# A change to a kernel

A Trainium2 kernel in Tile. Each change is traced through the code before it is run; then its result is given, and at the end why.

## The inputs

From the reference program:

~~~python
D_MODEL = 1024
BATCH = 1
SEQ = 1024
DEPTH = 1
ATTN_HEADS = 4
HEAD_DIM = 64
V_HEAD_DIM = 2 * HEAD_DIM
ATTN_WIDTH = ATTN_HEADS * V_HEAD_DIM
QK_WIDTH = ATTN_HEADS * 2 * HEAD_DIM
ROT_DIM = HEAD_DIM // 4
ROPE_THETA = 500000.0
Q_BLOCK = 128
LAMBDA_INIT_SCALE = 0.1
SSM_WIDTH = D_MODEL // 2
SSM_GROUP = 16
SSM_GROUPS = SSM_WIDTH // SSM_GROUP
SSM_STATE = 64
DT_MIN = 1e-3
DT_MAX = 1e-1
EPS = 1e-6
IN_SIZES = (QK_WIDTH, QK_WIDTH, ATTN_WIDTH, ATTN_WIDTH, SSM_WIDTH, SSM_WIDTH, D_MODEL, D_MODEL)
IN_WIDTH = sum(IN_SIZES)
IN_OFFSETS = tuple(int(o) for o in np.cumsum(IN_SIZES)[:-1])
kernel_name = "hybrid_diffattn_s5_encoder_block"
~~~

The reference program's inputs, by name, type and shape:

~~~text
x: float32 [1, 1024, 1024]
c: float32 [1, 1024]
positions: int32 [1, 1024]
w_ada: float32 [1, 1024, 3072]
b_ada: float32 [1, 3072]
g_pre: float32 [1, 1024]
w_in: float32 [1, 1024, 5120]
lam_qk: float32 [1, 4, 64]
g_subln: float32 [1, 128]
ssm_lam_re: float32 [1, 2, 32, 64]
ssm_lam_im: float32 [1, 2, 32, 64]
ssm_log_dt: float32 [1, 2, 32]
ssm_b_re: float32 [1, 2, 32, 64, 16]
ssm_b_im: float32 [1, 2, 32, 64, 16]
ssm_c_re: float32 [1, 2, 32, 16, 64]
ssm_c_im: float32 [1, 2, 32, 16, 64]
ssm_d: float32 [1, 512]
w_glu: float32 [1, 512, 512]
b_glu: float32 [1, 512]
w_up_attn: float32 [1, 512, 1024]
w_up_ssm: float32 [1, 512, 1024]
w_out: float32 [1, 1024, 1024]
g_final: float32 [1024]
~~~

## The kernel

This version passes the check below. Parts that the changes do not touch are left out, as marked.

~~~python
import math
from collections import deque
from contextlib import ExitStack
import concourse.bass as bass
import concourse.tile as tile
from concourse import mybir
from concourse._compat import with_exitstack
F32 = mybir.dt.float32
F32R = mybir.dt.float32r
I32 = mybir.dt.int32
AF = mybir.ActivationFunctionType
ALU = mybir.AluOpType
# ... lines 13 to 15 left out
P = 128
D = 1024
S = 1024
KD = D // P
T = 8
# ... lines 21 to 62 left out
):
    nc = tc.nc
    V, A, G, PE, SP = nc.vector, nc.scalar, nc.gpsimd, nc.tensor, nc.sync
# ... lines 66 to 71 left out
    def sub(o, a, b, e=None):
        tt(o, a, b, ALU.subtract, e)
    def ts(o, a, s1, s2, op0, op1=None, e=None):
        if op1 is None:
            (e or V).tensor_scalar(out=o, in0=a, scalar1=s1, scalar2=None, op0=op0)
        else:
            (e or V).tensor_scalar(out=o, in0=a, scalar1=s1, scalar2=s2, op0=op0, op1=op1)
    def stt(o, a, s, b, op0, op1):
        V.scalar_tensor_tensor(out=o, in0=a, scalar=s, in1=b, op0=op0, op1=op1)
    def act(o, i, f, **kw):
        A.activation(out=o, in_=i, func=f, **kw)
    def f32(ap):
        return ap.bitcast(F32)
    def split(hi, lo, src, lo_eng=None):
        act(hi, src, AF.Copy)
        sub(lo, src, f32(hi), lo_eng)
    pp = ctx.enter_context(tc.tile_pool(name="pp", bufs=1, side="left"))
    ps_mm = ctx.enter_context(tc.tile_pool(name="ps_mm", bufs=2, space=PSUM, side="left"))
    dr = ctx.enter_context(tc.tile_pool(name="dr", bufs=1, space=DRAM))
    cst = pp.tile([P, C_W], F32, name="cst")
    ident = cst[:, C_ID:C_ID + P]
    ones = pp.tile([P, 1], F32, name="ones")
    cols = pp.tile([P, 48], F32, name="cols")
    lamc = pp.tile([P, 1], F32, name="lamc")
    silc = pp.tile([P, KD], F32, name="silc")
    CC, CG, CB, CBG, CSUB = 0, 8, 16, 40, 44
    ud = dr.tile([512, S], F32, name="ud")
    yd = dr.tile([512, S], F32, name="yd")
    kd = dr.tile([8, P, 240], F32, name="kd")
    zsd = dr.tile([4, P, S], F32, name="zsd")
    gsd = dr.tile([8, P, S], F32, name="gsd")
    pad = dr.tile([8, P, S], F32, name="pad")
    ofd = dr.tile([4, P, S], F32, name="ofd")
    gad = dr.tile([8, P, S], F32, name="gad")
    zad = dr.tile([4, P, S], F32, name="zad")
    gd = dr.tile([1, D], F32, name="gd")
    w0 = w_in[0]
    OQ, OK, OV, OZA, OU, OZS, OGA, OGS = 0, 512, 1024, 1536, 2048, 2560, 3072, 4096
    GA1 = 3
    YF, YA, YB, YC, YL = 10.5, 2.6, 4.6, 2.8, 3.0
    NPE = (3, 4, 2, 1, 0, 0, 0, 1)
    WN = 16
    plan = []
    for b in range(4):
        plan.append((w0, OU + b * P, 8))
    for b in range(4):
        plan.append((w0, OZS + b * P, 8))
    for b in range(4):
        plan.append((w0, OZA + b * P, 8))
    for m in range(8):
        plan.append((w0, OGS + m * P, 8))
    for m in range(GA1):
        plan.append((w0, OGA + m * P, 8))
    for n in range(2):
        plan.append((w_glu[0], n * 2 * P, 4))
    for m in range(4):
        plan.append((w_up_ssm[0], m * 2 * P, 4))
    for o in (OQ, OK, OV):
        plan.append((w0, o, 8))
    for h in range(1, 4):
        for o in (OQ, OK, OV):
            plan.append((w0, o + h * P, 8))
    for m in range(GA1, 8):
        plan.append((w0, OGA + m * P, 8))
    for m in range(4):
        plan.append((w_up_attn[0], m * 2 * P, 4))
    w_state = {"load": 0, "split": 0, "get": 0, "eng": V}
    w_raw, w_hl = {}, {}
    def w_load(t=None):
        i = w_state["load"]
        if i >= len(plan):
            return
        src, c0, k = plan[i]
        n = 8 * P // k
        if t is None:
            t = pp.tile([P, 8 * P], F32, tag="wr", bufs=2, name="wr")
        SP.dma_start(out=t[:].rearrange("p (k n) -> p k n", k=k), in_=src[:, c0:c0 + n].rearrange("(k p) n -> p k n", p=P))
        w_raw[i] = t
        w_state["load"] += 1
    def w_split():
        i = w_state["split"]
        if i >= len(plan):
            return
# ... lines 155 to 161 stand in the diff
    def w_get(c0=None):
        i = w_state["get"]
        assert c0 is None or plan[i][1] == c0, (i, plan[i][1], c0)
        while w_state["load"] <= i:
            w_load()
        while w_state["split"] <= i:
            w_split()
        w_state["get"] += 1
        return w_hl.pop(i)
    def w_ahead():
        i = w_state["get"]
        while w_state["split"] <= min(i, len(plan) - 1):
            while w_state["load"] <= w_state["split"]:
                w_load()
            w_split()
        while w_state["load"] <= min(i + 1, len(plan) - 1):
            w_load()
    def unit(c0, K, rh, rl, evac, pool=None, w=None, off=0, ahead=True):
        wh, wl = w or w_get(c0)
        for hf in range(2):
            ps = (pool or ps_mm).tile([P, 512], F32, tag="mm", name="mm")
            sl = slice(hf * 512, hf * 512 + 512)
            n = 0
            for k in range(K):
                for a, r in ((wh, rh), (wh, rl), (wl, rh)):
                    PE.matmul(out=ps, lhsT=a[:, k, off:off + P], rhs=r[:, k, sl], start=(n == 0), stop=(n == 3 * K - 1))
                    n += 1
                if ahead and hf == 0 and k == 0:
                    w_ahead()
                yield 0.66
            evac(hf, sl, ps)
    def unit_pair(c0, rh, rl, evacs, pool=None):
        w = w_get(c0)
        for b in range(2):
            yield from unit(c0, 4, rh, rl, evacs[b], pool, w, b * P, b == 0)
    def run_all(g):
        for _ in g:
            pass
    def drive(main, fill):
        budget = 0.0
        for q in main:
            budget += q or 0.1
            while budget > 0:
                w = next(fill, None)
                if w is None:
                    budget = 0.0
                else:
                    budget -= w
    def chain(*gs):
        for g in gs:
            yield from g
    def rr_merge(*gs):
        gs = list(gs)
        while gs:
            for g in list(gs):
                if next(g, gs) is gs:
                    gs.remove(g)
                else:
                    yield 0.1
    def rsqrt_gen(pool, ss, n, scale, tg, res):
        v = pool.tile([P, n], F32, tag=tg + "v", name="rqv")
        i = pool.tile([P, n], I32, tag=tg + "i", name="nri")
        y = pool.tile([P, n], F32, tag=tg + "y", name="nry")
        t = pool.tile([P, n], F32, tag=tg + "t", name="nrt")
        res.append(y)
        ts(v, ss, scale, EPS, ALU.mult, ALU.add)
        yield
        ts(i, v[:].bitcast(I32), 1, None, ALU.logical_shift_right)
        yield
        ts(y[:].bitcast(I32), i, -1.0, float(0x5F3759DF), ALU.mult, ALU.add)
        yield
        for _ in range(3):
            mul(t, y, y)
            yield
            stt(t, t, -0.5, v, ALU.mult, ALU.mult)
            yield
            stt(y, t, 1.5, y, ALU.add, ALU.mult)
            yield
    def exp_precise(pool, dst, src, n, tg="ex"):
        xc = pool.tile([P, n], F32, tag=tg + "0", name="ex0")
# ... lines 242 to 308 left out
    def cmul(o_r, o_i, ar, ai, br, bi, t, e=None):
# ... lines 310 to 312 left out
        sub(o_r, o_r, t, e)
        mul(t, ai, br, e)
        add(o_i, o_i, t, e)
    def limit(g, n):
        for _ in range(n):
            if next(g, g) is g:
# ... lines 319 to 322 left out
    def startup():
# ... lines 324 to 326 left out
        xq = tc.alloc_tile_pool(name="xq", bufs=1, side="right")
# ... lines 328 to 343 left out
        def load_x(t):
            xt.append(xq.tile([P, D], F32, tag="x", bufs=T, name="x"))
            SP.dma_start(out=xt[t], in_=xv[t])
        def load_wa(k):
# ... lines 348 to 350 left out
            for a in range(2):
                SP.dma_start(out=w[:, :, a], in_=wav[:, :, a * D + k * P:a * D + k * P + P])
        SP.dma_start(out=cst, in_=cst_in)
# ... lines 354 to 374 left out
        for q in range(4):
            G.dma_start(out=dd[32 * q:32 * q + 32], in_=dv[q].partition_broadcast(32))
        G.dma_start(out=lq, in_=lam_qk[0].partition_broadcast(P))
# ... lines 378 to 388 left out
        def params_copy():
            pr_["pr"] = pr = sm("pr", 3)
            V.tensor_copy(out=pr, in_=pr_.pop("ps")[:, 0:96].rearrange("p (a g) -> p a g", a=3))
# ... lines 392 to 412 left out
        def csq(o_r, o_i, i_r, i_i, t):
# ... lines 414 to 417 left out
            sub(o_r, o_r, t)
            yield
        def grow(tab, n, m, t):
# ... lines 421 to 428 left out
            sub(o_r, o_r, t[0][:, 0:n])
            add(o_i, o_i, t[1][:, 0:n])
            yield
        def seed(tab, m):
            G.memset(tab[:, 0, 0], 1.0)
            G.memset(tab[:, 1, 0], 0.0)
# ... lines 435 to 438 left out
        def params_b():
            mag, sn, co, lr, li, den = (small[k] for k in ("mag", "sn", "co", "lr", "li", "den"))
            are, aim = sb("are"), sb("aim")
# ... lines 442 to 445 left out
            def coef():
# ... lines 447 to 455 left out
                sub(ci, ci, t1)
# ... lines 457 to 474 left out
            def e_pow():
                cur = (co, sn)
                t0 = sb("et0")
                for q in range(8):
# ... lines 479 to 481 left out
                    if q >= 2:
                        es.append(nxt)
                    if q == 1:
                        half.append(nxt)
# ... lines 486 to 507 left out
            def f_gen():
# ... lines 509 to 515 left out
                sub(fi, fi, t1)
# ... lines 517 to 521 left out
            mul(dd, dd, bc(cst[:, C_EYE:C_EYE + 16], 1, [P, 8, 16]), G)
            yield
        def put_tabs():
# ... lines 525 to 527 left out
            act(wt[0:64], small["wn"][0:64], AF.Copy)
            act(wt[64:P], small["wn"][64:P, :, ::-1, :], AF.Copy)
            yield 4.0
            for dst, nm in ((rb, "rbn"), (ra, "ran")):
                src = small[nm]
                act(dst[:, 0], src[:, 0], AF.Copy)
                act(dst[0:64, 1], src[0:64, 1], AF.Copy)
                act(dst[64:P, 1], src[64:P, 1], AF.Copy, scale=-1.0)
                yield 0.1
            tabs.update(wt=wt, rb=rb, ra=ra)
        def lam_gen():
# ... lines 539 to 547 left out
            sub(lamc, le[:, 1:2], le[:, 0:1])
# ... lines 549 to 553 left out
        def params_c():
# ... lines 555 to 557 left out
            for i, (bsrc, csrc) in enumerate(((b_re, c_re), (b_im, c_im))):
                SP.dma_start(out=bn[i], in_=bsrc[0].rearrange("d g p h -> g d (p h)"))
                for d in range(2):
                    SP.dma_start(out=cn[i][:, :, d, :], in_=csrc[0, d].rearrange("(t g) h p -> (g h) t p", t=4))
# ... lines 562 to 564 left out
            G.memset(bz, 0.0)
            yield 4.0
            for i in range(2):
# ... lines 568 to 571 left out
                act(bs[:, i], ps[:].rearrange("p (h g) -> p h g", h=16), AF.Copy)
# ... lines 573 to 576 left out
                act(bc_[:, i, :, :, 1], ps[:].rearrange("p (g h) -> p g h", h=16), AF.Copy)
# ... lines 578 to 580 left out
        def params_d():
# ... lines 582 to 592 left out
            for i in range(2):
                for d in range(2):
                    act(bz[64 * d:64 * d + 64, i, :, d, :], bb[64 * d:64 * d + 64, i].rearrange("p h g -> p g h"), AF.Copy,
# ... lines 596 to 621 left out
        def h_sc(k):
            ps = hps.pop(k)
# ... lines 624 to 658 left out
        def turn(t, k4):
# ... lines 660 to 667 left out
        def ev(t, k4, e):
            o, i = xnT[:, k4 * 4:k4 * 4 + 4, t * P:t * P + P], pss.pop((t, k4))[:].rearrange("p (k j) -> p k j", k=4)
            if e is V:
                V.tensor_copy(out=o, in_=i)
            else:
                act(o, i, AF.Copy)
# ... lines 674 to 677 left out
        def w_hi(i):
            wu[i] = [w_tile(i, "h")]
            act(wu[i][0], w_raw[i], AF.Copy)
        def w_lo(i):
            wu[i].append(w_tile(i, "l"))
            sub(wu[i][1], w_raw.pop(i), f32(wu[i][0]))
            if i < 3:
                w_state["split"] = w_state["get"] = max(i + 1, w_state["get"])
            else:
                w_hl[i] = tuple(t[:].rearrange("p (k n) -> p k n", k=8) for t in wu[i])
                w_state["split"] = i + 1
        hid = {}
        def h_hi(k, hf):
# ... lines 691 to 693 left out
            s, sl = hsc[k], slice(hf * 512, hf * 512 + 512)
# ... lines 695 to 699 left out
        def h_full(k):
            s = hsc.pop(k)
            act(xnT[:, k, :], xnT[:, k, :], AF.Identity, scale=s[:, 1:2], bias=s[:, 0:1])
        def h_lo(k):
            sub(hid["hl"][:, k, :], xnT[:, k, :], f32(hid["hh"][:, k, :]))
# ... lines 705 to 730 left out
        RG = [slice(0, 2), slice(2, 4), slice(4, 6), slice(6, 8)]
        ENG = {"V": V, "A": A}
        steps = {
            "q": sq, "i": silu_c, "a": lambda g: rs_act(RG[g]), "v": lambda g: run_all(rs_vec(RG[g])), "s": scale, "t": turn,
# ... lines 735 to 739 left out
        for s in START.split():
# ... lines 741 to 745 left out
        def u_evac(b):
            t = pp.tile([P, S], F32, tag="stg", bufs=2, name="uT")
            def f(hf, sl, ps):
                tv = t[:].rearrange("p (t j) -> p t j", t=T)[:, 4 - 4 * hf:8 - 4 * hf]
                act(tv[:, ::-1], ps[:].rearrange("p (t j) -> p t j", t=4), AF.Copy)
                if hf == 1:
                    SP.dma_start(out=ud[b * P:b * P + P, :], in_=t)
            return f
        for b in range(3):
            ev = u_evac(b)
            for hf in range(2):
                ev(hf, slice(hf * 512, hf * 512 + 512), upd[b, hf])
        st.release()
        def rest():
            w_state["eng"] = V
            sp2.append(tc.alloc_tile_pool(name="sp2", bufs=1, side="right"))
            s2p.append(tc.alloc_tile_pool(name="s2", bufs=1, side="right"))
            pc = params_c()
            yield next(pc)
# ... lines 765 to 770 left out
    def side_angles(rq):
        pi = rq.tile([P, T], I32, name="pi")
        pf = rq.tile([P, T], F32, name="pf")
        SP.dma_start(out=pi, in_=positions[0].rearrange("(j t) -> j t", t=T))
# ... lines 775 to 783 left out
    def ssm_main(t, ye):
# ... lines 785 to 789 left out
        def outer(o_r, o_i, br, bi, wr, wi, tmp):
            mul(o_r, br, wr)
            mul(tmp, bi, wi)
            sub(o_r, o_r, tmp)
# ... lines 794 to 796 left out
        def stage_a(i):
            g = slice(4 * i, 4 * i + 4)
# ... lines 799 to 806 left out
        def stage_rot(i):
            g = slice(4 * i, 4 * i + 4)
# ... lines 809 to 815 left out
        def stage_r(i):
# ... lines 817 to 819 left out
            act(rt, bc(r8[:, 4 * i:4 * i + 4], 2, [P, 4, P]), AF.Copy)
            G.memset(rt[0:64, :, 0:1], 0.0)
            G.memset(rt[64:P, :, P - 1:P], 0.0)
            for q in range(2):
                f = rr[:, q].rearrange("p g a b -> p g (a b)")
                act(f[:, :, 0:64][:, :, ::-1], f[:, :, 64:P], AF.Copy, scale=1.0 - 2.0 * q)
            d["rt"] = rt
        def stage_u(i):
            ut = hb.tile([P, 4, P], F32, tag="ut", bufs=2, name="ut")
            for q in range(4):
                r0 = (4 * i + q) * 16
                SP.dma_start(out=ut[:, q, :], in_=ud[r0:r0 + 16, :].rearrange("h (t j) -> t h j", t=T))
            st_[i]["ut"] = ut
        def stage_b(i):
# ... lines 834 to 836 left out
            for q in range(2):
# ... lines 838 to 840 left out
                act(gt[:, q], ps[:].rearrange("p (c q) -> p c q", c=4), AF.Copy)
            d.update(gt=gt)
        def stage_k(i):
# ... lines 844 to 853 left out
            act(kf[:, P:240], kp[:, 16:P], AF.Copy)
# ... lines 855 to 857 left out
            SP.dma_start(out=kd[i], in_=kf)
            m = hb.tile([P, 4, P], F32, tag="m", bufs=2, name="m")
            for c4 in range(4):
                src = kd[i, 32 * c4:32 * c4 + 16, :]
                SP.dma_start(out=m[:, c4, :], in_=toeplitz(src))
# ... lines 863 to 869 left out
        def stage_c(i):
# ... lines 871 to 885 left out
            sub(wv[:, 1], wv[:, 1], t1)
# ... lines 887 to 902 left out
        def stage_d(i):
            d = st_.pop(i)
# ... lines 905 to 912 left out
            sub(z[:, 1], z[:, 1], t1)
            return d, z
        def stage_e(i, d, z):
# ... lines 916 to 923 left out
            act(ys, yp, AF.Copy if i < NH - 1 else AF.Gelu_apprx_tanh)
            for c4 in range(4):
                r0 = (4 * i + c4) * 16
                SP.dma_start(out=yd[r0:r0 + 16, :].rearrange("h (t j) -> t h j", t=T), in_=ys[:, c4, :])
        NH = 8
        w_state["eng"] = V
        ang = side_angles(yep)
        next(ang)
# ... lines 932 to 945 left out
        for i in range(NH):
# ... lines 947 to 957 left out
            if prev is not None:
                stage_e(*prev)
            if i in (3, 5, 7):
                SP.dma_start(out=ye[:, (i - 3) // 2], in_=yd[(i - 3) // 2 * P:(i - 1) // 2 * P, :])
# ... lines 962 to 977 left out
    def side_evac(dst, m, func):
        t = pp.tile([P, S], F32, tag="stg", bufs=2, name="side")
        scale = 0.5 if func == AF.Tanh else 1.0
        def f(hf, sl, ps):
            act(t[:, sl], ps, func, scale=scale)
            if hf == 1:
                SP.dma_start(out=dst[m], in_=t)
# ... lines 985 to 1000 left out
    def side_prep(rq, ps2):
        xs = rq.tile([P, 2, T, 2, 64], F32, name="xs")
        G.memset(xs[:, 0], 1.0)
        G.memset(xs[:, 1], 0.0)
        wg = {}
        def load_wg(kk):
            if kk < KD:
                wg[kk] = rq.tile([P, D], F32, tag="wg", bufs=4, name="wg")
                SP.dma_start(out=wg[kk], in_=w_ada[0, kk * P:kk * P + P, 2 * D:3 * D])
        bg = rq.tile([1, D], F32, name="bg")
        SP.dma_start(out=bg, in_=b_ada[0, 2 * D:3 * D].unsqueeze(0))
# ... lines 1012 to 1033 left out
        for kk in range(KD):
            w = wg.pop(kk)
# ... lines 1036 to 1046 left out
        for hf in range(2):
            ps = ps2.tile([1, 512], F32, tag="tp", bufs=2, name="gp")
            PE.matmul(out=ps, lhsT=ones, rhs=acc[:, hf * 512:hf * 512 + 512], start=True, stop=True)
            act(gr[:, hf * 512:hf * 512 + 512], ps, AF.Copy, scale=0.5)
            yield
        SP.dma_start(out=gd, in_=gr)
    SB, SC = 4, 4
    def s2_main():
# ... lines 1055 to 1059 left out
        def load_g(m):
            if m < 8:
                gts[m] = yp.tile([P, S], F32, tag="gt", bufs=3, name="gt")
                SP.dma_start(out=gts[m], in_=gsd[m])
        yq = tc.alloc_tile_pool(name="yq", bufs=1, side="right")
        yh = yq.tile([P, 4, S], F32R, name="yh")
        yl = yq.tile([P, 4, S], F32R, name="yl")
        zts = {}
        def load_z(n):
            if n < 4:
                zts[n] = yq.tile([P, S], F32, tag="zt", bufs=2, name="zt")
                SP.dma_start(out=zts[n], in_=zsd[n])
        co = yp.tile([P, T * 8], F32, name="cos")
        sn = yp.tile([P, T * 8], F32, name="sin")
        yp.tile([P, 120], F32, name="pad")
        G.tensor_copy(out=co, in_=rt["co"])
        G.tensor_copy(out=sn, in_=rt["sn"])
        rt.update(co=co, sn=sn)
        t = yq.tile([P, S], F32, name="yt")
        for r in range(2):
            SP.dma_start(out=t[64 * r:64 * r + 64], in_=yd[3 * P + 64 * r:3 * P + 64 * r + 64, :])
        yield 2.0
        for b in range(3):
            split(yh[:, b], yl[:, b], ye[:, b])
            yield 1.5
        load_z(0)
        load_z(1)
        act(t[0:64], t[0:64], AF.Gelu_apprx_tanh)
        split(yh[:, 3], yl[:, 3], t)
        yield 1000.0
        def glu_ev(n):
            def ev(hf, sl, ps):
                zt = zts[n]
                sg = yq.tile([P, 512], F32, tag="sg", bufs=2, name="sg")
                mul(zt[:, sl], zt[:, sl], (ye[:, n] if n < 3 else t)[:, sl])
                act(sg, ps, AF.Sigmoid, bias=cols[:, CBG + n:CBG + n + 1])
                mul(sg, sg, zt[:, sl])
                split(y2h[:, n, sl], y2l[:, n, sl], sg)
                if hf == 1:
                    load_z(n + 2)
            return ev
        for n in range(0, 4, 2):
            for q in unit_pair(n * P, yh, yl, [glu_ev(n), glu_ev(n + 1)]):
                yield q
            if n == 0:
                for m in range(3):
                    load_g(m)
        yq.release()
        yep.release()
        p2 = tc.alloc_tile_pool(name="p2", bufs=1, side="left")
        cosT = p2.tile([P, S], F32, name="cosT")
        sinT = p2.tile([P, S], F32, name="sinT")
        rt.update(p2=p2, cosT=cosT, sinT=sinT)
        yg = tc.alloc_tile_pool(name="yg", bufs=1, side="right")
        prep = side_prep(yg, ps2)
        pts = {}
        def up_ev(m):
            def ev(hf, sl, ps):
                gt = gts[m]
                if hf == 0:
                    pts[m] = yg.tile([P, S], F32, tag="pt", bufs=2, name="pt")
                stt(pts[m][:, sl], gt[:, sl], 1.0, ps, ALU.add, ALU.mult)
                if hf == 1:
                    A.dma_start(out=pad[m], in_=pts[m])
                    load_g(m + 3)
            return ev
        for m in range(0, 8, 2):
            for q in unit_pair(m * P, y2h, y2l, [up_ev(m), up_ev(m + 1)]):
                next(prep, None)
                yield q
        run_all(prep)
        yg.release()
        yp.release()
        ps2.release()
    drive(s2_main(), s1_fill)
    p2, cosT, sinT = rt["p2"], rt["cosT"], rt["sinT"]
    po = tc.alloc_tile_pool(name="po", bufs=1, side="right")
    p3 = tc.alloc_tile_pool(name="p3", bufs=1, side="right")
    ps3 = tc.alloc_tile_pool(name="ps_3", bufs=1, space=PSUM, side="right")
    heads = {}
    pend = deque()
    def pop():
        if pend:
            pend.popleft()()
    def flush():
        while pend:
# ... lines 1146 to 1151 stand in the diff
                pop()
            yield q
    def rope_unit(c0, scale, h, finish):
        t = {}
        def ev(hf, sl, ps):
            if hf == 0:
                t["q"] = p3.tile([P, S], F32R, tag="ta", bufs=2, name="rq")
            tq = t["q"]
            lo = tq
            q = f32(tq[:, sl])
            e = V if h == 0 else G
            act(q, ps, AF.Copy, scale=scale)
            def turn():
                sh = p3.tile([P, 512], F32, tag="tb", name="rs")
                V.stream_shuffle(out=sh, in_=q, mask=ROPE_SWAP)
                mul(sh, sh, sinT[:, sl], e)
                mul(q, q, cosT[:, sl], e)
                add(q, q, sh, e)
            def cut():
                if hf == 0:
                    t["h"] = p3.tile([P, S], F32R, tag="tc", name="rh")
                hi = t["h"]
                act(hi[:, sl], q, AF.Copy)
# ... lines 1175 to 1183 stand in the diff
        heads.setdefault(h, {})["qq"] = qq
        def finish(hi, lo, sl):
            for cc in range(2):
                for r, t in enumerate((hi, lo)):
                    SP.dma_start(out=f32(qq[64 * r:64 * r + 64, cc, sl]), in_=f32(t[64 * cc:64 * cc + 64, sl]))
            heads[h]["q_done"] = True
            if h == 0 and sl.start == 0:
                turn_q(0)
        yield from rope_unit(OQ + h * P, 0.125, h, finish)
    def prep_k(h):
        kk = p3.tile([P, 2, S], F32R, tag="kk", bufs=2, name="kk")
        heads[h].update(kk=kk)
        def finish(hi, lo, sl):
            for cc in range(2):
                for r, t in enumerate((hi, lo)):
                    SP.dma_start(out=f32(kk[64 * r:64 * r + 64, cc, sl]), in_=f32(t[64 * cc:64 * cc + 64, sl]))
        yield from rope_unit(OK + h * P, 1.0, h, finish)
    qb_t = {}
    def turn_q(p):
        h, q = divmod(p, 4)
        if h > 3:
            return
        qq = heads[h]["qq"]
        assert heads[h].get("q_done")
        qb_t[p] = qb = p3.tile([P, 2, 256], F32R, tag="qb", bufs=2, name="qb")
        tok = slice(q * 256, q * 256 + 256)
        for r in range(2):
            SP.dma_start(out=f32(qb[64 * r:64 * r + 64]), in_=f32(qq[64 - 64 * r:P - 64 * r, :, tok]))
    def prep_v(h):
        vt = p3.tile([P, S], F32, tag="tv", name="vt")
        heads[h]["vt"] = vt
        def ev(hf, sl, ps):
            act(vt[:, sl], ps, AF.Copy)
        yield from unit(OV + h * P, 8, hh, hl, ev)
    def make_v(h):
        vt = heads[h].pop("vt")
        vh = p3.tile([P, 8, P], F32R, tag="vh", name="vh")
        vl = p3.tile([P, 8, P], F32R, tag="vl", name="vl")
        for hf in range(2):
            ps = ps3.tile([P, 4, P], F32, tag="tp", bufs=2, name="tp")
            for k in range(4):
                PE.transpose(ps[:, k, :], vt[:, (hf * 4 + k) * P:(hf * 4 + k + 1) * P], ident)
            split(vh[:, hf * 4:hf * 4 + 4], vl[:, hf * 4:hf * 4 + 4], ps)
        heads[h].update(vh=vh, vl=vl)
    def load_za(h):
        heads[h]["of"] = pp.tile([P, S], F32, tag="stg", bufs=2, name="of")
        SP.dma_start(out=heads[h]["of"], in_=zad[h])
    def s3_fill():
        for h in range(1, 4):
            yield from prep_q(h)
            yield from prep_k(h)
            yield from prep_v(h)
        yield from lazy_units([(OGA + m * P, gad, m, AF.Tanh) for m in range(GA1, 8)])
    e_t, wt_t = {}, {}
    def qk(g):
# ... lines 1239 to 1245 stand in the diff
        tb = slice(i % 2 * P, i % 2 * P + P)
        nm = po.tile([P, 2], F32, tag="nm", bufs=2, name="nm")
        zz = po.tile([P, 2], F32, tag="zz", bufs=2, name="zz")
        es = []
        for cc in range(2):
            sc = ps3.tile([P, S], F32, tag="sc", bufs=2, name="sc")
            for hf in range(2):
                sl = slice(hf * 512, hf * 512 + 512)
                PE.matmul(out=sc[:, sl], lhsT=H["qq"][:, cc, tok], rhs=H["kk"][:, cc, sl], start=True, stop=False)
                PE.matmul(out=sc[:, sl], lhsT=qb_t[g // 2][:, cc, tb], rhs=H["kk"][:, cc, sl], start=False, stop=True)
            V.tensor_reduce(out=nm[:, cc:cc + 1], in_=sc, axis=AX.X, op=ALU.max, negate=True)
            e = p3.tile([P, S], F32, tag="e", bufs=4, name="e")
            act(e, sc, AF.Exp, bias=nm[:, cc:cc + 1], accum_out=zz[:, cc:cc + 1])
            es.append(e)
        e_t[g] = (es, zz)
        if g % 2 == 0:
            turn_q(g // 2 + 1)
    def mix(g):
        h, i = divmod(g, 8)
        es, zz = e_t[g]
        r = heads[h]["zr"][:, i]
        w = po.tile([P, 1], F32, tag="wm", bufs=2, name="wm")
        V.reciprocal(out=r, in_=zz)
        stt(w, r[:, 1:2], zz[:, 0:1], lamc, ALU.mult, ALU.mult)
        stt(es[0], es[1], w[:, 0:1], es[0], ALU.mult, ALU.add)
        e_t[g] = es[0]
    def transpose_w(g):
        p, s = divmod(g, 2)
        if s == 0:
            wt_t[p] = (p3.tile([P, 8, 256], F32R, tag="wth", name="wth"),
                       p3.tile([P, 8, 256], F32R, tag="wtl", name="wtl"))
        wh, wl = wt_t[p]
        e = e_t.pop(g)
        for hf in range(2):
            ps = ps3.tile([P, 4, P], F32, tag="tp", bufs=2, name="tp")
            for k in range(4):
                kt = hf * 4 + k
                PE.transpose(ps[:, k, :], e[:, kt * P:kt * P + P], ident)
            split(wh[:, hf * 4:hf * 4 + 4, s * P:s * P + P], wl[:, hf * 4:hf * 4 + 4, s * P:s * P + P], ps)
    def pv(p):
        h, q = divmod(p, 4)
        H = heads[h]
        wh, wl = wt_t.pop(p)
        ps = ps3.tile([P, 512], F32, tag="tp", bufs=2, name="pv")
        n = 0
        for kt in range(8):
            for a, r in ((H["vh"], wh), (H["vh"], wl), (H["vl"], wh)):
                PE.matmul(out=ps[:, 0:256], lhsT=a[:, kt, :], rhs=r[:, kt, :], start=(n == 0), stop=(n == 23))
                n += 1
        act(H["o"][:, q * 256:q * 256 + 256], ps[:, 0:256], AF.Copy)
    def o_turn(h):
        H = heads[h]
        o = H["o"]
        H["on"] = on = o[:].rearrange("p (t e) -> p t e", t=8)
        for hf in range(2):
            ps = ps3.tile([P, 4, P], F32, tag="tp", bufs=2, name="tp")
            for k in range(4):
                PE.transpose(ps[:, k, :], o[:, (hf * 4 + k) * P:(hf * 4 + k + 1) * P], ident)
            act(on[:, hf * 4:hf * 4 + 4], ps, AF.Copy)
    def o_norm(h, e=G, big=None):
        H = heads[h]
        on, zr, o = H["on"], H["zr"], H["o"]
        ss = po.tile([P, 8], F32, tag="oss", name="oss")
        z2 = po.tile([P, 8], F32, tag="wm", bufs=2, name="z2")
        for hf in range(2):
            sl = slice(hf * 512, hf * 512 + 512)
            if big is None:
                jk = p3.tile([P, 512], F32, tag="tb", name="sq")
            else:
                jk = big[:, sl]
            act(jk, o[:, sl], AF.Square)
            yield
            V.tensor_reduce(out=ss[:, 4 * hf:4 * hf + 4], in_=jk.rearrange("p (t e) -> p t e", t=4) if big is not None
                            else jk[:].rearrange("p (t e) -> p t e", t=4), axis=AX.X, op=ALU.add)
        mul(z2, zr[:, :, 0], zr[:, :, 0])
        mul(ss, ss, z2)
        yield
        res = []
        for n, _ in enumerate(rsqrt_gen(po, ss, 8, 1.0 / P, "o", res)):
            if n % 3 == 2:
                yield
        rs = res[0]
        mul(rs, rs, zr[:, :, 0])
        mul(on, on, bc(rs[:], 2, [P, 8, P]), e)
        yield
    def o_back(h):
        H = heads.pop(h)
        on, of = H["on"], H["of"]
        pss = []
        for hf in range(2):
            ps = ps3.tile([P, 512], F32, tag="tp", bufs=2, name="tp")
            for k in range(4):
                PE.transpose(ps[:, k * P:k * P + P], on[:, hf * 4 + k, :], ident)
            pss.append(ps)
        for hf, ps in enumerate(pss):
            sl = slice(hf * 512, hf * 512 + 512)
            stt(of[:, sl], ps, cols[:, CSUB:CSUB + 1], of[:, sl], ALU.mult, ALU.mult)
        return of
    def s3_main():
        run_all(with_pend(chain(prep_q(0), prep_k(0), prep_v(0)), 1))
        flush()
        make_v(0)
# ... lines 1348 to 1369 stand in the diff
            fa += FD * (1 - 2 * odd)
            if g < NG:
                qk(g)
            if 1 <= g <= NG:
                mix(g - 1)
            if g >= 3 and odd:
                pv((g - 3) // 2)
            spot(0, g)
            yield fa / 2
            spot(1, g)
            yield fa / 2
            if 1 <= g <= NG:
                transpose_w(g - 1)
# ... lines 1383 to 1391 stand in the diff
    op = tc.alloc_tile_pool(name="op", bufs=1, side="right")
    oh = op.tile([P, 4, S], F32R, name="oh")
    ol = op.tile([P, 4, S], F32R, name="ol")
    sgs, pts = {}, {}
    def load_m(m):
        if m < 8:
            sgs[m] = op.tile([P, S], F32, tag="sg", bufs=3, name="sga")
            SP.dma_start(out=sgs[m], in_=gad[m])
            pts[m] = op.tile([P, S], F32, tag="pt", bufs=3, name="pta")
            SP.dma_start(out=pts[m], in_=pad[m])
    def s3_tail():
        o_turn(3)
        load_za(3)
        norm = o_norm(3, V, op.tile([P, S], F32, tag="pt", bufs=3, name="sq2"))
        next(norm)
        ofl = []
        for h in range(3):
            ofl.append(op.tile([P, S], F32, tag="sg", bufs=3, name="ofl"))
            SP.dma_start(out=ofl[h], in_=ofd[h])
        next(norm)
        yield 3.0
        run_all(norm)
        for h in range(3):
            split(oh[:, h], ol[:, h], ofl[h])
            yield 3.0
        of = o_back(3)
        split(oh[:, 3], ol[:, 3], of)
        yield 1000.0
    drive(s3_tail(), fill3)
    ps3.release()
    hpq[1].release()
    hpq[0].release()
    mp = tc.alloc_tile_pool(name="mp", bufs=1, side="left")
    ps4 = tc.alloc_tile_pool(name="ps_4", bufs=1, space=PSUM, side="right")
    mh = mp.tile([P, 8, S], F32R, name="mh")
    ml = mp.tile([P, 8, S], F32R, name="ml")
    wq = tc.alloc_tile_pool(name="wq", bufs=1, side="left")
    class Pool4:
        @staticmethod
        def tile(*a, **k):
            k["tag"] = "m4"
            return ps4.tile(*a, bufs=6, **k)
    wv = w_out[0].rearrange("(k p) n -> p k n", p=P)
    ov = out[0].rearrange("(j t) d -> t j d", t=T)
    xv = x[0].rearrange("(j t) d -> t j d", t=T)
    wo = []
    def load_wo(hf, pool):
        woh = pool.tile([P, 8, 512], F32R, name="woh")
        wol = pool.tile([P, 8, 512], F32R, name="wol")
        wo.append((woh, wol))
        raws = {}
        def load(j):
            if j < 4:
                raws[j] = wq.tile([P, 8 * P], F32, tag="wor", bufs=2, name="wor")
                SP.dma_start(out=raws[j][:].rearrange("p (k n) -> p k n", k=2),
                             in_=wv[:, 2 * j:2 * j + 2, hf * 512:hf * 512 + 512])
        load(0)
        load(1)
        for j in range(4):
            yield
            split(woh[:, 2 * j:2 * j + 2].rearrange("p k n -> p (k n)"),
                  wol[:, 2 * j:2 * j + 2].rearrange("p k n -> p (k n)"), raws[j])
            load(j + 2)
    wgen = load_wo(0, wq)
    late = []
    def merge_late():
        if late:
            m, sl = late.pop(0)
            split(mh[:, m, sl], ml[:, m, sl], pts[m][:, sl])
            if sl.start > 0:
                load_m(m + 3)
    def merge_ev(m):
        def ev(hf, sl, ps):
            sg, pt = sgs[m], pts[m]
            stt(sg[:, sl], sg[:, sl], 1.0, ps, ALU.add, ALU.mult)
            add(pt[:, sl], pt[:, sl], sg[:, sl], G if m < 7 else V)
            merge_late()
            late.append((m, sl))
        return ev
    for m in range(3):
        load_m(m)
    w_state["eng"] = V
    for m in range(0, 8, 2):
        for n, _ in enumerate(unit_pair(m * P, oh, ol, [merge_ev(m), merge_ev(m + 1)], Pool4)):
            if m == 0 and n == 12 or m in (2, 4) and n in (2, 10):
                next(wgen, None)
    merge_late()
    run_all(wgen)
    op.release()
    po.release()
    fp = tc.alloc_tile_pool(name="fp", bufs=1, side="right")
    xr = []
    for t in range(T):
        a = fp.tile([P, D], F32, tag="xr", bufs=T, name="xr")
        SP.dma_start(out=a, in_=xv[t])
        xr.append(a)
        if t == 0:
            gate = pp.tile([P, D], F32, tag="wh", bufs=2, name="gate")
            SP.dma_start(out=gate, in_=gd[0].partition_broadcast(P))
            wgen = load_wo(1, fp)
            next(wgen)
    gf = pp.tile([P, D], F32, tag="wl", bufs=2, name="gf")
    SP.dma_start(out=gf, in_=g_final.partition_broadcast(P))
# ... lines 1495 to 1508 left out
    def cut(t, hf, lo, n):
        ps = Pool4.tile([P, 512], F32, name="op")
        woh, wol = wo[hf]
        tok = slice(t * P, t * P + P)
        i = 0
        for k in range(8):
            for a, r in ((mh, woh), (mh, wol), (ml, woh)):
                PE.matmul(out=ps[:, 0:n], lhsT=a[:, k, tok], rhs=r[:, k, lo:lo + n], start=(i == 0), stop=(i == 23))
                i += 1
        return ps[:, 0:n]
# ... lines 1519 to 1529 left out
    def finish(t, rs):
        stt(xr[t], xr[t], rs, gf, ALU.mult, ALU.mult)
        SP.dma_start(out=ov[t], in_=xr[t])
    for t in range(T):
        part(t, slice(0, 512), cut(t, 0, 0, 512), 0)
        next(wgen, None)
        ts(cc[:, t:t + 1], sq[:, t, 0:1], 1.0 / D, EPS, ALU.mult, ALU.add)
    for t in range(T - 1):
        part(t, slice(512, D), cut(t, 1, 0, 512), 1)
        rs = inv(t, 1)
        if t < T - 2:
            finish(t, rs)
    t = T - 1
    mul(xg[:, 0:512], xr[t][:, 0:512], gf[:, 0:512], G)
    part(t, slice(512, 768), cut(t, 1, 0, 256), 1)
    finish(T - 2, rs)
    part(t, slice(768, D), cut(t, 1, 256, 256), 2,
# ... lines 1547 to 1549 left out
    act(xg[:, 0:512], xg[:, 0:512], AF.Copy, scale=rs)
    SP.dma_start(out=ov[t][:, 0:512], in_=xg[:, 0:512])
# ... lines 1552 to 1568 left out
def kernel(**inputs):
# ... lines 1570 to 1577 left out
    for name, a in named:
        arrays[f"in_{name}_dram"] = a
        args.append(nc.dram_tensor(f"in_{name}_dram", a.shape, _mybir.dt.from_np(a.dtype), kind="ExternalInput").ap())
    args.append(nc.dram_tensor("out_0_dram", (1, S, D), F32, kind="ExternalOutput").ap())
# ... lines 1582 to 1586 left out
~~~

## The check

Each version is built for the chip and then run in the instruction-level simulator with its race detector on. The run must end, and the outputs must be finite and agree with the reference within bounds. A version can fail by a data race, a semaphore race, a deadlock, NaN or inf, wrong values, a read of memory that it has not written, or a refusal by the build. The simulator fills memory that was never written with NaN and refuses most reads of bytes that still belong to an earlier tile. Tile gives a tile its slot at its first write; tiles of one tag take their slots in the order in which the code first writes them, while other ready work may be reordered; a deadlock over slots is found when the kernel is built. The race detector takes semaphore waits and drains, with what follows from them, as order. Queue order serves between TensorE's matmuls and transposes, except in the row-tile case below; on another engine it does not order a compute instruction's write after an earlier compute instruction's read, whatever the distance. It also counts as data races, when nothing orders them, two engines on one PSUM bank and 32-partition quadrant, reads included; two matmuls from different row tiles of one tiling mode into one bank and quadrant; and two Pool instructions in which different Q7 cores both read or both write the same 16 partitions, the cores being counted from each operand's start partition. A wait on an engine's compute instruction covers its earlier compute instructions. Most reads of SBUF or PSUM bytes last written under another tensor's name are refused, padding included.

## Change 1, to the kernel above

~~~diff
--- before.py
+++ after.py
@@ -155,7 +155,12 @@
         r = w_raw.pop(i)
         h = pp.tile([P, 8 * P], F32R, tag="wh", bufs=2, name="wh")
         l = pp.tile([P, 8 * P], F32R, tag="wl", bufs=2, name="wl")
-        split(h, l, r, w_state["eng"])
+        act(h, r, AF.Copy)
+        if w_state["eng"] is G:
+            for j in range(0, 8 * P, 512):
+                sub(l[:, j:j + 512], r[:, j:j + 512], f32(h[:, j:j + 512]), G)
+        else:
+            sub(l, r, f32(h))
         k = plan[i][2]
         w_hl[i] = tuple(t[:].rearrange("p (k n) -> p k n", k=k) for t in (h, l))
         w_state["split"] += 1
@@ -1146,6 +1151,15 @@
             pop()
     def skip():
         pass
+    def pop_turn():
+        while pend:
+            kind, fn = pend.popleft()
+            fn()
+            if kind == "turn":
+                break
+    def pop_cut():
+        if pend and pend[0][0] == "cut":
+            pend.popleft()[1]()
     def with_pend(g, every):
         for n, q in enumerate(g):
             if q is not None and n % every == 0:
@@ -1175,9 +1189,11 @@
                 sub(lo[:, sl], q, f32(hi[:, sl]), e)
                 if h == 0:
                     finish(hi, lo, sl)
-            pend.extend([turn, skip, skip, cut])
-            if hf == 1 and h > 0:
-                pend.append(lambda: finish(t["h"], lo, slice(0, S)))
+            def cut_all():
+                cut()
+                if hf == 1:
+                    finish(t["h"], lo, slice(0, S))
+            pend.extend([turn, skip, skip, cut] if h == 0 else [("turn", turn), ("cut", cut_all)])
         yield from unit(c0, 8, hh, hl, ev)
     def prep_q(h):
         qq = p3.tile([P, 2, S], F32R, tag="qq", bufs=2, name="qq")
@@ -1239,7 +1255,8 @@
         h, i = divmod(g, 8)
         H = heads[h]
         if i == 0:
-            flush()
+            while pend:
+                pop_turn()
             H["o"] = po.tile([P, S], F32, tag="o", bufs=2, name="o")
             H["zr"] = po.tile([P, 8, 2], F32, tag="zr", bufs=2, name="zr")
         tok = slice(i * P, i * P + P)
@@ -1348,22 +1365,26 @@
         w_state["eng"] = G
         NG = 32
         gens = {}
+        STEPS = ((3, 2), (4, 0), (5, 0), (5, 1), (6, 0), (6, 1), (7, 0), (7, 1))
         def spot(s, g):
             h, i = divmod(g, 8)
-            if g < 8:
+            if s == 0:
+                pop_turn()
+            if s == 2 and i >= 5:
+                pop_cut()
+            if (i, s) == (0, 0) and h >= 2:
+                SP.dma_start(out=ofd[h - 2], in_=o_back(h - 2))
+            if not 1 <= h < 4:
                 return
-            if (i, s) == (2, 0) and h < 4:
+            if (i, s) == (2, 0):
                 make_v(h)
-            if (i, s) == (2, 1) and h < 4:
+            if (i, s) == (3, 1):
                 o_turn(h - 1)
                 gens[h] = o_norm(h - 1)
-            elif h in gens and next(gens[h], gens) is gens:
-                gens.pop(h)
-            if (i, s) == (5, 0):
+            if (i, s) in STEPS:
+                next(gens[h], None)
+            if (i, s) == (7, 0):
                 load_za(h - 1)
-            if (i, s) == (6, 0):
-                assert h not in gens
-                SP.dma_start(out=ofd[h - 1], in_=o_back(h - 1))
         for g in range(NG + 2):
             fa, fb = (FA, FB) if g < 24 else (LA, LB)
             odd = g % 2
@@ -1383,9 +1404,9 @@
             yield fb / 2
             spot(2, g)
             yield fb / 2
-    FA, FB, FD = 3.1, 1.0, 1.0
+    FA, FB, FD = 3.2, 1.0, 1.0
     LA, LB = 2.45, 1.0
-    fill3 = with_pend(s3_fill(), 2)
+    fill3 = s3_fill()
     drive(s3_main(), fill3)
     p3.release()
     p2.release()
~~~

### Trace

1. The diff, hunk by hunk.
 - `w_split`: `split(h, l, r, eng)` becomes one ACT copy, then two 512-column `sub`s on G, or one whole `sub` otherwise. Tags `wh`, `wl`, `wr`.
 - New `pop_turn` and `pop_cut`, which expect `(kind, fn)` pairs in `pend`.
 - `rope_unit`: heads above 0 queue `("turn", turn), ("cut", cut_all)`, with `finish` folded into the second cut. Tags `ta`, `tb`, `tc`.
 - `qk`: `flush()` becomes a `pop_turn` loop.
 - `spot`: pops at s=0 and at s=2 for i>=5. `o_turn` moves from (2,1) to (3,1), `o_norm` steps follow `STEPS`, `load_za` moves to (7,0), and `o_back(h-2)` moves to (0,0) of the next head.
 - `FA` 3.1 to 3.2; `fill3` loses `with_pend`.

2. `w_split`. Are the operands legal and is every byte written? j takes 0 and 512, which covers 1024 columns. `f32(h[:, j:j + 512])` is the same slice-then-bitcast form as `f32(hi[:, sl])`. All operands are SBUF, which GpSimd can reach. Both Pool instructions start at partition 0, so each Q7 core keeps its own partitions, and they write disjoint columns. The TensorE reads of `l` depend on both writes, and Tile creates those waits. In the else branch, `sub` with no engine goes through `tt`, whose body is left out; `ts` beside it uses `(e or V)`, and `eng` is only ever V or G.

3. Mixed kinds in `pend`. Could `pop()` call a pair, or `pop_turn` unpack a bare function? Bare functions are queued only for h == 0, inside `run_all(with_pend(chain(prep_q(0), ...), 1))`, and `flush()` follows at once. `fill3` is first advanced by `drive` after s3_main's first yield, so pairs arrive only after that. The printed code has no later `flush`; `qk` uses the new loop. Closed.

4. Pacing: is `heads[h].get("q_done")` true at each `turn_q`? A g pair adds 5.2 + 3.2 = 8.4, a unit costs 16 × 0.66 = 10.56, and a head 31.68. The evac for hf 0 runs on the 9th `next`, and hf 1 on the 17th.
 - Head 1: the hf 0 evac needs a total above 5.28 (g=1, first yield); hf 1 needs above 10.56 (g=2, second yield). spot(0,2) runs turn 0, spot(0,3) cut 0 and turn 1, and spot(0,4) cut 1 with `finish`. `turn_q(4)` is called in qk(6).
 - Head 2: hf 1 arrives at g=10 (above 42.24), the turn runs at g=11 and the cut at g=12; it is needed at g=14.
 - Head 3: hf 1 at g=17 (above 73.92), turn at 18, cut at 19; it is needed at g=22.
 The assertion holds each time.

5. K and V. K1 hf 1 arrives at g=4; spot(0,5) runs cut 0 and turn 1, and `pop_cut` at (5,2) the last cut. K3 hf 1 arrives at g=20, is turned at 21 and cut at (5,2) of g=21. V3 ends above 95.04, at g=22, before qk(24). The single `tv` slot: V2 is first written about g=13, after make_v(1) at g=10; V3 about g=21, after make_v(2) at g=18.

6. Slots `ta` (2) and `tc` (1). Cuts leave the queue in order, so Q's `finish` is traced before K's first cut writes `rh`. Q2's `ta` write at g=8 follows Q1's finish at g=4. `qq` and `kk` of head 2 are written at g=12 and g=13, after head 0's last reads at g=7. In `cut_all`, `t["h"]` exists because hf 0's cut ran first.

7. `o_norm` steps. The yields are: after act 0; after reduce 0 and act 1; after reduce 1 and the `ss` products; four from rsqrt (its 12 yields, every third one passed on); one at the end. That makes 8, and `STEPS` has 8 entries from (3,2) to (7,1). The multiply of `on` is therefore traced at (7,1), before `o_back` at the next (0,0). gens[h] is created at (3,1), before its first `next`.

8. `tb` has one slot, shared by `rs` and `sq`. Does a turn fall between writing `sq` and reducing it? At g=11, s=2, act 0 writes sq. K2's hf 0 evac came at g=11's first yield, so spot(0,12) pops Q's cut and then K's turn, whose `stream_shuffle` first-writes `rs` before reduce 0 is traced in the same spot. The shuffle must wait for sq's release.
 Is that a cycle? Reduce 0 needs only act 0 and its own `ss`; act 0 needs the g=11 turn's `rs` to be released, which depends on G operations already traced. Reduce 0 needs nothing from the waiting shuffle, so it is ready VectorE work that may be scheduled ahead. Then shuffle, G's mul/mul/add, act 1. Act 1 and the turn at g=13 repeat the pattern. No cyclic dependence appears, and same-tag order sq, rs, sq, rs is kept.

9. `o` and `zr`, two slots each. Head h's `o` is first written by pv(4h) at g=8h+3; `o_back(h-2)` reads its `on` at g=8h. `zr` of head h is first written by mix at g=8h+1, while o_norm(h-2) ends at g=8h-1. `o_turn(h-1)` at g=8h+3 follows pv(4h-1) at g=8h+1. `z2` is written and consumed within one step.

10. `o_back` coverage. h=2, 3 and 4 at i=0 give heads 0, 1 and 2 at g=16, 24 and 32; the loop reaches 33, and the `not 1 <= h < 4` return comes after that line. So all three `ofd` rows that `s3_tail` loads are written. `load_za(h-1)` at (7,0) supplies `of` first. `of` holds one `stg` slot for one g, and a side tile has the other; the side tile's release does not depend on `of`.

11. Tail. `fill3` as a bare generator yields numeric costs, and `yield 1000.0` drains the remaining lazy units before `load_m` reads `gad`. The `lazy_units` body is left out. No new tile is added, so space is unchanged.

12. Weighing. No certain fault was found. The riskiest new access is the `rs` write into the single `tb` slot at g=12 ahead of the pending reduce of `sq`. It is closed by `V.tensor_reduce(out=ss[:, 4 * hf:4 * hf + 4], ...)` depending on nothing later than act 0. A build deadlock there is the leading remaining risk. The forecast is a pass.

Verdict before the run: it passes the check (chance of passing: 80 in 100).

### Result

The version deadlocked.

~~~text
DeadlockException: Deadlock detected!
Tile rs_5076 (needed by I-5077, InstStreamShuffle from kernel.py::1180) is waiting for a slot of tag 'tb' of pool 'p3' (bufs=1); all of that tag's slots are held by sq_5040.
If the tiles on a line above must be live at the same time, raise bufs= for their tag or give some of them another tag.
  line 1603, in kernel: with _tile.TileContext(nc) as tc:
~~~

## Trying a fix

Tile `rs_5076`, first written by shuffle I-5077, waits for the one `tb` slot, which `sq_5040` holds. By the trace's pacing, `STEPS` entry (3, 2) writes `sq` with `act(jk, o[:, sl], AF.Square)` at g=11 and stops at `yield`. At g=12 `pop_turn()` in `spot(0, g)` traces K's turn, and only then does (4, 0) trace `V.tensor_reduce`. The slot's only release thus stands behind the waiting shuffle on VectorE, and the build did not get past it. The new `STEPS` and `pop_turn` set this order; g=13 repeats it for the second half. Each `sq` must be read before any turn can be traced. Moving the `yield` behind the reduce does so for both halves and all heads; a second `tb` slot would need SBUF space.

~~~diff
--- before.py
+++ after.py
@@ -1332,7 +1332,7 @@
                 jk = big[:, sl]
             act(jk, o[:, sl], AF.Square)
-            yield
             V.tensor_reduce(out=ss[:, 4 * hf:4 * hf + 4], in_=jk.rearrange("p (t e) -> p t e", t=4) if big is not None
                             else jk[:].rearrange("p (t e) -> p t e", t=4), axis=AX.X, op=ALU.add)
+            yield
         mul(z2, zr[:, :, 0], zr[:, :, 0])
         mul(ss, ss, z2)
~~~

Every `sq` is now written and reduced within one step, and every turn uses up its `rs` within one call, so no tile of `tb` is needed after the next one's first write. The generator still yields 8 times, so `STEPS` still completes the norm at (7, 1), and the tail's calls still fit. No space is added. The remaining risk is another slot wait, in `stg`, `ta` or a left-out line, that this deadlock hid. Chance of passing: 85 in 100.

The patched version passed the check.

The run confirms that no first write to `tb` waits any longer for a reader traced after it, and no second fault showed in the check. The patch cures the fault: square and reduce of a half are now traced in one step, and the eight `STEPS` entries stay. It gives up the pause between them, in the tail's `o_norm(3, V, ...)` too, which did not need the patch because it passes `big` and so takes no `tb` tile. The patched version was not run on a chip.

## Why change 1 failed

A slot is freed only after the last use of the tile that holds it. The right to reorder ready work does not promise that a reader traced after the waiting first write is brought forward, even where no printed data dependence holds it back; the result shows that it was not. Why it was not is not printed. Before the change, pacing alone likely kept turns out from between a square and its reduce.

On a chip. The build stops while the instructions are being ordered, so no program exists and nothing reaches a chip.

The trace in hindsight. Step 8 went wrong. It found the exact pair and order, then closed the question by calling reduce 0 "ready VectorE work that may be scheduled ahead". That took the lack of a data dependence as a guarantee. The order was printed: `p3` has `bufs=1` and `tb` names no other count, `pop_turn()` heads `spot`, and the `STEPS` line comes after it. Step 12 repeated the error by resting on what the reduce depends on, while rightly naming a build deadlock there as the leading risk.

No step asked what kept the shared tag safe before the change. There the printed pacing puts the squares and reduces of `o_norm(0)`, traced while `h` is 1, at fill totals of about 45.6 to 47.15. Q2's second turn is queued just above 42.24 and popped soon after, and K2's first is queued only above 47.52, so likely no turn fell between. That was timing, not structure.

The counts in steps 7 and 8 hold: eight yields for eight entries, and K2's arrival in g=11. The patched version keeps both and makes the place of the turns irrelevant to the `tb` slot.

To carry over. When a change re-paces generators that share a tag with N slots (here one), list first writes and last uses in code order, and check that each tile's last use is traced before the first write of the tile N places later. Where it is not and both are on one engine, as here, a deadlock is not yet proven, but nothing printed rules it out. A reader that merely has no data dependence on the waiting writer does not close the question.
